# A change to a kernel

A Trainium2 kernel in raw Bass. Each change is traced through the code before it is run; then its result is given, and at the end why.

## The inputs

From the reference program:

~~~python
D_MODEL = 1024
BATCH = 1
SEQ = 256
DEPTH = 1
POOL_WIDTH = D_MODEL // 2
POOL_WINDOWS = (2, 4, 8, 16)
POOL_GROUPS = len(POOL_WINDOWS)
POOL_GC = POOL_WIDTH // POOL_GROUPS
HEAD_DIM = 64
ATTN_HEADS = (D_MODEL // 2) // HEAD_DIM
ATTN_WIDTH = ATTN_HEADS * HEAD_DIM
MOBA_BLOCK = 256
MOBA_TOPK = 3
QUERY_CHUNK = 64
ROPE_THETA = 500000.0
ROT_DIM = HEAD_DIM // 4
N_BRANCH = 2
IN_WIDTH = 2 * POOL_WIDTH + 4 * ATTN_WIDTH + N_BRANCH * D_MODEL
EPS = 1e-6
DEPTH_2 = 2
CHUNK = 64
Q_BLOCK = 128
N_HEADS_SB = 8
N_HEADS_DIFF = 4
N_HEADS_CHUNK = D_MODEL // HEAD_DIM
D_SB = N_HEADS_SB * HEAD_DIM
D_DIFF = N_HEADS_DIFF * 2 * HEAD_DIM
D_MIX = D_SB + D_DIFF
D_IN_EVEN = 3 * D_SB + 3 * D_DIFF
ROT_DIM_2 = HEAD_DIM // 4
LEFT_CHUNKS = 8
BAND = (LEFT_CHUNKS + 1) * CHUNK
REL_CLIP = 128
N_REL = 2 * REL_CLIP + 1
D_FF_DENSE = 2816
N_EXPERTS = 8
TOP_K = 2
D_FF_EXPERT = 3584
RMS_EPS = 1e-6
N_EVEN = (DEPTH_2 + 1) // 2
N_ODD = DEPTH_2 // 2
F32 = jnp.float32
DEPTH_3 = 2
def setup_inputs(seed=0):
    out = dict(first_inputs(seed))
    for name, value in second_inputs(seed + 1).items():
        if name != "x":
            out[name + "_2"] = value
    for name, value in third_inputs(seed + 2).items():
        if name != "x":
            out[name + "_3"] = value
    return out
def setup_inputs(seed=0):
    import zlib
    import numpy as np
    out = dict(_drawn_inputs(seed))
    spreads = {}
    factors = {'b_ada': 2.69,
     'ev_q_norm_2': 3.016,
     'od_attn_norm_2': 2.671,
     'od_q_norm_2': 3.609,
     'od_k_norm_2': 3.009,
     'nsa_pe_k_3': 64.0,
     'nsa_pe_v_3': 4.875,
     'norm_g_3': 3.029,
     'nsa_w_ck1_3': 4.294,
     'nsa_w_ck2_3': 4.076}
    for name, (base, spread) in spreads.items():
        noise = np.random.default_rng([zlib.crc32(name.encode()), seed]).standard_normal(out[name].shape)
        drawn = base * np.exp(spread * noise) if base else spread * noise
        out[name] = jnp.asarray(drawn.astype(out[name].dtype))
    for name, factor in factors.items():
        out[name] = (out[name] * factor).astype(out[name].dtype)
    return out
~~~

## The kernel

This version passes the check below. Parts that the changes do not touch are left out, as marked.

~~~python
from contextlib import ExitStack
import numpy as np
import concourse.bass as bass
from concourse import mybir
F32 = mybir.dt.float32
F32R = mybir.dt.float32r
BF16 = mybir.dt.bfloat16
I32 = mybir.dt.int32
ALU = mybir.AluOpType
ACT = mybir.ActivationFunctionType
AX = mybir.AxisListType
S = 256
TT = S // 128
D = 1024
KD = D // 128
DH = 64
RING = 6
SPLIT = 3
SLOT = 2048
# ... lines 20 to 24 left out
CF = F_EXP // 512
MOE_CHUNKS = 6 * CF
TILE_MAX = 11
NCMP = 15
CPAD = 32
# ... lines 30 to 62 left out
    end = (np.arange(128) % CPAD) * 16 + 31
# ... lines 64 to 82 left out
def build(nc, t):
    ctx = ExitStack()
    with ctx:
        def sb(name, shape, dt=F32):
            return ctx.enter_context(nc.sbuf_tensor(name, shape, dt))
        def sem(name):
            return ctx.enter_context(nc.semaphore(name))
# ... lines 90 to 93 left out
        HTL = sb("HTL", [128, 4, S], F32R)
        P = sb("P", [128, TT, 5120])
        QT = sb("QT", [128, 8, S])
# ... lines 97 to 99 left out
        WH = sb("WH", [128, SPLIT, SLOT], F32R)
        WL = sb("WL", [128, SPLIT, SLOT], F32R)
# ... lines 102 to 110 left out
        ones = sb("ones", [128, 128])
# ... lines 112 to 122 left out
        bank = [ctx.enter_context(nc.psum_tensor(f"bank{b}", [128, 512], F32)) for b in range(8)]
# ... lines 124 to 129 left out
        def row(name):
# ... lines 131 to 135 left out
        stream = []
        def chunk(ap, nk, n):
            assert nk * n <= SLOT
            stream.append((ap, nk, n))
            return len(stream) - 1
        def kcols(w, c0, n, k0=0, nk=KD):
            return w[k0 * 128:(k0 + nk) * 128, c0:c0 + n].rearrange("(k p) n -> p k n", p=128)
        def cols(w, c0, n):
            k = w.shape[0] // 128
            nk = min(k, SLOT // n)
            return [(chunk(kcols(w, c0, n, k0, nk), nk, n), k0, nk) for k0 in range(0, k, nk)]
        def rows_of(w, k0, k):
            return [(chunk(kcols(w, 0, D, a, 2), 2, D), a - k0, 2) for a in range(k0, k0 + k, 2)]
        w = {n: t[n][0] for n in ("w_ada", "w_in", "w_pool_up", "w_attn_up", "w_out", "ev_w_in_2", "ev_w_out_2",
# ... lines 150 to 162 stand in the diff
        c_in2 = [cols(w["ev_w_in_2"], c, 512) for c in in2_order]
        c_out2 = rows_of(w["ev_w_out_2"], 0, KD)
# ... lines 165 to 174 left out
        N0 = len(stream)
# ... lines 176 to 212 left out
        moe_at = {key: c for c, key in enumerate(moe_order)}
        assert len(moe_order) == MOE_CHUNKS and MOE_CHUNKS % RING == 0 and MOE_CHUNKS % SPLIT == 0
        landed = [sem(f"landed{s}") for s in range(RING)]
        hi_made, lo_made = sem("hi_made"), sem("lo_made")
# ... lines 217 to 224 stand in the diff
        ada_in = sem("ada_in")
        small_in = sem("small_in")
        ones_set = sem("ones_set")
        const_set = sem("const_set")
        vec_ready = sem("vec_ready")
        vec_set = sem("vec_set")
        dve_chain = sem("dve_chain")
# ... lines 232 to 246 left out
            def pe(self, pe, ready=lambda i: None):
                for i in range(self.n):
                    ready(i)
                    if i >= 4 and self.split:
                        pe.wait_ge(turn_dve, self.bd + i - 3)
                    elif i >= 4:
                        pe.wait_ge(turn_dve if i % 2 else turn_act, (self.bd if i % 2 else self.ba) + (i - 4) // 2 + 1)
                    for j, (src, _, _) in enumerate(self.items[2 * i:2 * i + 2]):
                        for tt in range(TT):
                            last = nc.tensor.transpose(bank[4 + i % 4][:, j * S + tt * 128:j * S + tt * 128 + 128],
                                                       src(tt), ident[:, :])
                    last.then_inc(turn_ready, 1)
# ... lines 259 to 285 left out
            def wait_tiles(self, eng, n):
                eng.wait_ge(turn_dve, self.bd + -(-n // 2))
        class HeadTransposes:
# ... lines 289 to 296 left out
            def pe(self, pe, first=0, end=None):
                for i in range(first, self.n if end is None else end):
                    key, srcs, _, _ = self.groups[i]
                    if i >= 4:
                        pe.wait_ge(turn_dve if i % 2 else turn_act, (self.bd if i % 2 else self.ba) + (i - 4) // 2 + 1)
                    for j, src in enumerate(srcs):
                        for tt in range(TT):
                            at_ = j * S + (1 - tt if key else tt) * 128
                            last = nc.tensor.transpose(bank[4 + i % 4][:, at_:at_ + 128], src(tt), ident[:, :])
                    last.then_inc(turn_ready, 1)
            def act(self, act, first=0, end=None):
                for i in range(first, self.n if end is None else end, 2):
                    key, _, dest, how = self.groups[i]
# ... lines 310 to 317 left out
            def dve(self, dve, first=0, end=None):
                for i in range(first + 1, self.n if end is None else end, 2):
                    key, _, dest, how = self.groups[i]
# ... lines 321 to 328 left out
            def wait(self, eng):
                eng.wait_ge(turn_act, self.ba + self.na)
                eng.wait_ge(turn_dve, self.bd + self.nd)
            def wait_queries(self, eng):
                eng.wait_ge(turn_act, self.ba + 2)
                eng.wait_ge(turn_dve, self.bd + 2)
        def three(out, x, wt, k, start, stop, check=False):
            nc.tensor.matmul(out, x[0], wt[0][:, k, :], start=start, stop=False, skip_group_check=check)
            nc.tensor.matmul(out, x[0], wt[1][:, k, :], start=False, stop=False, skip_group_check=check)
            return nc.tensor.matmul(out, x[1], wt[0][:, k, :], start=False, stop=stop, skip_group_check=check)
        class Project:
            def __init__(self, jobs, lhs, scale=None):
# ... lines 341 to 368 stand in the diff
                    for tt in range(TT):
                        last = nc.scalar.activation(dest(tt), bank[(2 * c + tt) % 4][:, 0:width], func,
                                                    scale=stat[:, self.scale + tt:self.scale + tt + 1]
                                                    if self.scale is not None else 1.0)
                    last.then_inc(proj_act, 1)
                    if c in beside:
# ... lines 375 to 381 stand in the diff
                        dve.wait_ge(proj_act, self.ba + c + 1)
                        beside[c]()
            def wait(self, eng):
                eng.wait_ge(proj_act, self.ba + len(self.jobs))
        class OutProduct:
# ... lines 387 to 389 left out
            def pe(self, pe, first=True, last_=True, operand=None, closes=False):
                total = self.chunks[-1][1] + self.chunks[-1][2]
                for n, k0, nk in self.chunks:
                    if operand:
                        operand.wait_tiles(pe, k0 + nk - (0 if operand.n > 2 else self.chunks[0][1]))
                    wt = take(pe, n)
                    closing = closes and n == self.chunks[-1][0]
                    order = [(k, half, tt) for k in range(nk) for tt in range(TT) for half in range(2)]
                    if closing:
                        order = [(k, half, tt) for half, tt in PARTS for k in range(nk)]
                    for k, half, tt in order:
                        cut = [x[:, :, half * 512:half * 512 + 512] for x in wt]
                        last = three(self.outs(half, tt)[:, :], self.lhs(k0 + k, tt), cut, k,
                                     first and k0 + k == 0, last_ and k0 + k == total - 1, check=True)
                        if closing and k == nk - 1 and (half, tt) != PARTS[-1]:
# ... lines 405 to 413 stand in the diff
            def __init__(self, units, dv, bias, finish, pe_mask=None, bias_ready=None):
# ... lines 415 to 420 left out
            def pe(self, pe):
                U, G = len(self.units), self.G
                for i in range(U + 3):
                    if i < U:
                        q, k, _ = self.units[i]
                        b = bank[4 + i % 2]
                        if i >= 2:
                            pe.wait_ge(maxed, self.u + i - 1)
                        for t0, (a, n) in enumerate(((0, 128), (128, 256))):
                            last = nc.tensor.matmul(b[:, a:a + n], q[:, a:a + 128], k[:, 128 - 128 * t0:256], start=True,
                                                    stop=not self.pe_mask, skip_group_check=True)
                            if self.pe_mask:
                                last = nc.tensor.matmul(b[:, a:a + 128], identb[:, :], self.pe_mask[:, :], start=False,
                                                        stop=True, skip_group_check=True)
                        last.then_inc(scored, 1)
                    if 2 <= i < U + 2:
                        j = i - 2
                        pe.wait_ge(exped, self.u + j + 1)
                        if j >= 2:
                            pe.wait_ge(copied, self.u + j - 1)
                        for c in range(3):
                            last = nc.tensor.transpose(bank[6 + j % 2][:, c * 128:c * 128 + 128],
                                                       E[j % 3][:, c * 128:c * 128 + 128], ident[:, :])
                        last.then_inc(turned, 1)
                    if i >= 3:
                        j = i - 3
                        g, uu = j // G, j % G
                        pe.wait_ge(copied, self.u + j + 1)
                        if uu == 0 and g >= 2:
                            pe.wait_ge(grouped, self.g + g - 1)
                        v, p, o = self.units[j][2], PT[j % 2], slice(uu * self.dv, (uu + 1) * self.dv)
                        nc.tensor.matmul(bank[g % 2 * 2][:, o], p[:, 0:128], v(0), start=True, stop=True,
                                         skip_group_check=True)
                        nc.tensor.matmul(bank[g % 2 * 2 + 1][:, o], p[:, 128:256], v(1), start=True, stop=False,
                                         skip_group_check=True)
                        nc.tensor.matmul(bank[g % 2 * 2 + 1][:, o], p[:, 256:384], v(0), start=False, stop=True,
                                         skip_group_check=True).then_inc(valued, 1)
# ... lines 458 to 494 left out
            def wait(self, eng):
                eng.wait_ge(grouped, self.g + len(self.units) // self.G)
# ... lines 497 to 519 left out
        def normed(gain, of=None):
            src = O if of is None else of
            return [(lambda tt, k=k: src[:, tt, k * 128:k * 128 + 128], xt_dest(k), gain and col(gain[0], gain[1] + k))
                    for k in range(KD)]
        xt = lambda kt, tt: (XTH[:, kt, tt * 128:tt * 128 + 128], XTL[:, kt, tt * 128:tt * 128 + 128])
        pcol = lambda c0, n: (lambda tt: P[:, tt, c0:c0 + n])
        ss_ready, ms_ready = sem("ss_ready"), sem("ms_ready")
# ... lines 527 to 535 stand in the diff
        roped1 = sem("roped1")
        TQ1 = HeadTransposes(query_pairs(1024, 4, 0, -0.125), key_pairs(1536, 4, 0, odd1))
        d_made, d_copied, y_made, y_gated = sem("d_made"), sem("d_copied"), sem("y_made"), sem("y_gated")
        O_FLAT = O[:, :, :].rearrange("p t n -> p (t n)")
# ... lines 540 to 548 stand in the diff
        XT1 = P[:, :, 3072:4096].rearrange("p t (k s) -> p t k s", s=S)
        def vec_rows(name, i=0, n=8):
            return vec[:, VEC_ROWS[name][0] + i:VEC_ROWS[name][0] + i + n]
# ... lines 552 to 745 left out
        def nsa_finish(dve, g):
# ... lines 747 to 759 left out
            dve.sem_inc(w_made, 1)
# ... lines 761 to 777 left out
        def link(dve, ins):
            counts["dve"] += 1
            ins.then_inc(dve_chain, 1)
            dve.wait_ge(dve_chain, counts["dve"])
        def link_act(act, ins):
            counts["act"] += 1
            ins.then_inc(act_chain, 1)
            act.wait_ge(act_chain, counts["act"])
        def link_pool(pool, ins):
            counts["pool"] += 1
            ins.then_inc(pool_chain, 1)
            pool.wait_ge(pool_chain, counts["pool"])
        def reach(eng, signal, count, n, per_tile=MOE_CHUNKS):
            eng.wait_ge(signal, moe_tiles[eng.engine] * per_tile + count if after_moe(n) else count)
        def take(pe, n):
# ... lines 793 to 798 stand in the diff
            nc.scalar.activation(wh, slot_ap(n, nk, width), ACT.Copy).then_inc(hi_made, 1)
        def split_lo(dve, n, nk, width):
            wh, wl = parts(n, nk, width)
            nc.vector.tensor_tensor(wl, slot_ap(n, nk, width), wh.bitcast(F32), ALU.subtract).then_inc(lo_made, 1)
        def split_until(eng, end):
            start = next_split.get(eng.engine, 0)
            limit = len(stream) if eng.engine in moe_tiles else N0
# ... lines 806 to 821 stand in the diff
            dve.wait_ge(ms_ready, counts["root"])
# ... lines 823 to 833 left out
        def scaled(eng, kind="root"):
            eng.wait_ge(ms_ready, counts[kind])
# ... lines 836 to 842 left out
        def square(act, tt, src, col0=0, to=1):
# ... lines 844 to 858 left out
        def add_to_x(dve, seam, last_part, before=lambda: None, beside=lambda: None):
# ... lines 860 to 940 left out
        def gather(pe, w):
            pe.wait_ge(m_sel, w + 1)
            pe.wait_ge(o_copied, 2)
            for k in range(8):
                for tt in range(TT):
                    last = nc.tensor.matmul(bank[1 + 2 * (k // 4)][:, (k % 4) * 128:(k % 4) * 128 + 128],
                                            O[:, tt, k * 128:k * 128 + 128], MSEL[:, tt, :], start=tt == 0, stop=tt == 1,
                                            skip_group_check=True)
# ... lines 949 to 964 left out
        def moe_hi(act, w, cs):
# ... lines 966 to 977 stand in the diff
        def _(sp):
            def load(n):
                ap, nk, width = stream[n]
                if n >= RING:
                    reach(sp, lo_made, n - RING + 1, n)
                sp.dma_start(slot_ap(n, nk, width), ap).then_inc(landed[n % RING], 16)
# ... lines 984 to 988 left out
            gate, up, down = (t[n][0] for n in ("od_we_gate_2", "od_we_up_2", "od_we_down_2"))
            blocks = rows.rearrange("(w p) n -> w p n", p=128)
            def load_expert(i, e):
                for c, (what, f, half_) in enumerate(moe_order):
                    n = N0 + c
                    sp.wait_ge(lo_made, i * MOE_CHUNKS + (n - RING + 1))
                    if what == "down":
                        k0 = 4 * f + 2 * half_
                        src = down[e, k0 * 128:(k0 + 2) * 128, :].rearrange("e (k p) n -> p (e k) n", p=128)
                    else:
                        nk, width = expert_chunk(n)
# ... lines 1000 to 1002 left out
                    sp.dma_start(slot_ap(n, *expert_chunk(n)), src).then_inc(landed[n % RING], 16)
# ... lines 1004 to 1025 left out
        def _(pool):
# ... lines 1027 to 1043 left out
            pool.wait_ge(const_set, 8)
            def causal():
# ... lines 1046 to 1051 stand in the diff
            pool.wait_ge(ones_set, 10)
            nc.gpsimd.memset(UNSEEN[0:64, 64:128], BIG).then_inc(mask_set, 1)
# ... lines 1054 to 1058 left out
            pool.wait_ge(rel_in, 64)
            for j in range(2):
                bias = P[:, j, 3072:5120].rearrange("p (h b n) -> p h b n", h=8, b=2)
                nc.gpsimd.tensor_tensor(bias[:, :, 0, :], UNSEEN[:, 0:128].unsqueeze(1).to_broadcast([128, 8, 128]),
                                        bias[:, :, 0, :], ALU.subtract).then_inc(rel_set, 1)
# ... lines 1064 to 1079 left out
            pool.sem_inc(y_sent, 16)
            pool.wait_ge(iota_set, 2)
            for half_ in range(2):
                pool.wait_ge(x_half, 4 * 3 + 2 * half_ + 2)
                nc.gpsimd.tensor_copy(O[:, :, 512 * half_:512 * half_ + 512],
                                      X[:, :, 512 * half_:512 * half_ + 512]).then_inc(o_copied, 1)
# ... lines 1086 to 1120 left out
            pool.sem_inc(all_sent, 1)
# ... lines 1122 to 1153 left out
        def _(act):
            act.dma_start(O[0:NVEC_IN, 1, 0:128], t["vec"]).then_inc(vec_in, 16)
# ... lines 1156 to 1175 stand in the diff
                    for k in range(2 * i, 2 * i + 2):
                        out = XTH[:, k, :] if dest is XTH else XT1[:, k // 4, k % 4, :]
# ... lines 1178 to 1205 stand in the diff
            AUP1.splits(act)
            act.wait_ge(gate_ps, 1)
            for half_ in range(2):
                nc.scalar.activation(GATE[:, 512 * half_:512 * half_ + 512], bank[half_][:, :], ACT.Copy).then_inc(gate_set, 1)
            TM1.act(act)
            TM1.wait(act)
            for j in range(2):
                for b in range(2):
                    act.dma_start(P[:, j, 3072:5120].rearrange("p (h b n) -> p h b n", h=8, b=2)[:, :, b, :],
                                  t["rel"][:, 8 * j:8 * j + 8, 128 * (1 - b):128 * (1 - b) + 128]).then_inc(rel_in, 16)
# ... lines 1216 to 1234 left out
            def st_write(key, ins):
                counts["act"] += 1
                written[key] = counts["act"]
                ins.then_inc(act_chain, 1)
# ... lines 1239 to 1266 left out
            for f, (c0, n) in enumerate(ff):
# ... lines 1268 to 1271 left out
                for tt in range(TT):
                    nc.scalar.activation(HID[:, f % 2, tt, 0:n], gate_bank(f, tt)[:, 0:n], ACT.Silu,
                                         scale=stat[:, tt:tt + 1]).then_inc(ffn_silu, 1)
# ... lines 1275 to 1287 left out
            nc.scalar.activation(RH, RW[:, :, :], ACT.Copy).then_inc(r_hi, 1)
# ... lines 1289 to 1294 left out
            nc.scalar.activation(LGT, bank[0][0:NEXP, 0:S], ACT.Copy).then_inc(lg_out, 1)
# ... lines 1296 to 1303 left out
            with act.Fori(0, tiles) as w:
                def hidden_hi(f):
                    act.wait_ge(m_T, w * CF + (f + 1))
                    nc.scalar.activation(MHT[f % 2][0], bank[4 + f % 2][:, :], ACT.Copy).then_inc(m_Th, 1)
                done = SPLIT
                for j, (f0, f1) in enumerate(pairs_):
# ... lines 1310 to 1316 stand in the diff
                        nc.scalar.activation(MHID[:, f % 2, 0, :], bank[f % 2][:, :], ACT.Silu).then_inc(m_silu, 1)
                    if j:
                        for f in range(*pairs_[j - 1]):
                            hidden_hi(f)
                moe_hi(act, w, range(done, moe_at["up", LAST, pieces(LAST) - 1] + SPLIT))
                done = moe_at["up", LAST, pieces(LAST) - 1] + SPLIT
                gathered_hi(act, w + 1)
# ... lines 1324 to 1330 stand in the diff
            next_split[act.engine] = N0 + SPLIT
            norm_act(act, 4, T6)
# ... lines 1333 to 1347 left out
            def block_hi(i, j):
# ... lines 1349 to 1351 left out
                nc.scalar.activation(XBH, block_tiles(i, j), ACT.Copy).then_inc(c_hi, 1)
# ... lines 1353 to 1355 left out
            def hidden_copy(i):
                act.wait_ge(c_hT, i + 1)
                nc.scalar.activation(CHT[i], bank[6 + i][:, 0:256], ACT.Copy).then_inc(c_hTh, 1)
# ... lines 1359 to 1380 left out
            nc.scalar.activation(X[:, 0, :], O[:, 0, :], ACT.Copy, scale=stat[:, 0:1]).then_inc(x_done, 1)
        @block.vector
        def _(dve):
# ... lines 1384 to 1392 stand in the diff
            scaled(dve)
            for tt in range(TT):
                nc.vector.tensor_scalar(XN[:, tt, :], X[:, tt, :], stat[:, tt:tt + 1], None, ALU.mult).then_inc(xn_set, 1)
            dve.wait_ge(vec_ready, 2)
# ... lines 1397 to 1415 stand in the diff
                        for k in range(2 * i, 2 * i + 2):
                            last = nc.vector.tensor_scalar(XT1[:, k // 4, k % 4, :], bank[4 + i][:, k % 2 * S:k % 2 * S + S],
                                                           SCALE[:, k:k + 1], SHIFT[:, k:k + 1], ALU.mult, ALU.add)
# ... lines 1419 to 1426 stand in the diff
            def pooled():
# ... lines 1428 to 1437 left out
            def angles():
# ... lines 1439 to 1459 left out
                        link(dve, last)
# ... lines 1461 to 1476 stand in the diff
                    if i < 3:
# ... lines 1478 to 1488 left out
            dve.wait_ge(gate_set, 2)
# ... lines 1490 to 1668 left out
            with dve.Fori(0, tiles) as w:
# ... lines 1670 to 1674 left out
                def hidden_lo(f):
                    dve.wait_ge(m_Th, w * CF + (f + 1))
                    nc.vector.tensor_tensor(MHT[f % 2][1], bank[4 + f % 2][:, :], MHT[f % 2][0].bitcast(F32),
                                            ALU.subtract).then_inc(m_Tl, 1)
                done = SPLIT + 2
                for j, (f0, f1) in enumerate(pairs_):
                    last_gate = moe_at["gate", j, pieces(j) - 1]
# ... lines 1682 to 1690 left out
                    last_up = moe_at["up", j, pieces(j) - 1]
# ... lines 1692 to 1698 stand in the diff
                        nc.vector.tensor_tensor(MHID[:, f % 2, 1, :], bank[2 + f % 2][:, :], MHID[:, f % 2, 0, :],
                                                ALU.mult).then_inc(m_mul, 1)
                gathered_lo(dve, w + 1)
# ... lines 1702 to 1708 stand in the diff
            next_split[dve.engine] = N0 + SPLIT
# ... lines 1710 to 1717 left out
            def forget():
                dve.wait_ge(f_ln, 1)
                nc.vector.scalar_tensor_tensor(out=FX, in0=FX, scalar=0.0, in1=FA, op0=ALU.min,
                                               op1=ALU.subtract).then_inc(f_log, 1)
# ... lines 1722 to 1855 left out
        def _(pe):
            pe.wait_ge(vec_in, 16)
# ... lines 1858 to 1894 stand in the diff
                TQ1.pe(pe)
            def differences():
                pe.wait_ge(band_in, 32)
                pe.wait_ge(proj_act, P1.ba + 4)
                TQ1.wait(pe)
                for g in range(4):
                    out = bank[4 + g // 2][:, 256 * (g % 2):256 * (g % 2) + 256]
                    nc.tensor.matmul(out, P[:, 0, g * 128:g * 128 + 128], BAND[:, g, 0:256], start=True, stop=False,
                                     skip_group_check=True)
# ... lines 1904 to 1906 left out
            def mixed_groups():
                pe.wait_ge(d_copied, 1)
                for tt in range(TT):
                    for g in range(4):
                        last = nc.tensor.matmul(bank[6 + tt][:, g * 128:g * 128 + 128],
# ... lines 1912 to 1918 stand in the diff
            A1.pe(pe)
# ... lines 1920 to 1936 stand in the diff
            pe.wait_ge(gate_set, 2)
            OUT1.pe(pe, operand=TM1, closes=True)
# ... lines 1939 to 1949 left out
            for i in range(8):
# ... lines 1951 to 1956 left out
                nc.tensor.matmul(z[:, 256:384], k[:, 0:128], q[:, 128:256], start=False, stop=True,
                                 skip_group_check=True).then_inc(st_z, 1)
            for i in range(11):
                if i < 8:
# ... lines 1961 to 1963 left out
                    nc.tensor.matmul(r[:, 128:256], neg_ones[:, :], e[:, 256:384], start=False, stop=True,
                                     skip_group_check=True)
                    nc.tensor.matmul(r[:, 256:384], neg_tri[:, :], e[:, 256:384], start=False, stop=True,
                                     skip_group_check=True).then_inc(st_r, 1)
# ... lines 1968 to 2248 left out
~~~

## The check

Each version is built for the chip and then run in the instruction-level simulator with its race detector on. The run must end, and the outputs must be finite and agree with the reference within bounds. A version can fail by a data race, a semaphore race, a deadlock, NaN or inf, wrong values, a read of memory that it has not written, or a refusal by the build. The simulator fills memory that was never written with NaN and refuses most reads of bytes that still belong to an earlier tile.

## Change 1, to the kernel above

~~~diff
--- before.py
+++ after.py
@@ -150,13 +150,25 @@
                                   "ev_w_gate_2", "ev_w_up_2", "ev_w_down_2", "od_w_qkv_2", "od_w_out_2",
                                   "od_router_2", "fox_w_in_3", "fox_w_out_3", "nsa_w_in_3", "nsa_w_ck1_3",
                                   "nsa_w_ck2_3", "nsa_w_cv1_3", "nsa_w_cv2_3", "nsa_w_out_3")}
-        def ada_chunks(i):
-            return [(chunk(kcols(w["w_ada"], D * i, D, a, 2), 2, D), a, 2) for a in range(0, KD, 2)]
-        c_scale = ada_chunks(1)
-        c_shift = [cols(w["w_ada"], 512 * i, 512) for i in range(2)]
         in1_order = [1024, 1536, 2048, 0, 512, 2560, 3072, 3584, 4096, 4608]
-        c_in1 = [cols(w["w_in"], c, 512) for c in in1_order]
-        c_gate1 = ada_chunks(2)
+        ada = {}
+        def ada_half(kind, h):
+            for n, k0, nk in cols(w["w_ada"], {"scale": D, "shift": 0}[kind] + 512 * h, 512):
+                ada[n] = kind, h, k0, nk
+        def in1_half(c, half_):
+            return chunk(kcols(w["w_in"], in1_order[c], 512, 4 * half_, 4), 4, 512), 4 * half_, 4
+        def ada_gate(a):
+            ada[chunk(kcols(w["w_ada"], 2 * D, D, a, 2), 2, D)] = "gate", 0, a, 2
+        c_in1 = [[] for _ in in1_order]
+        for h in range(2):
+            ada_half("scale", h)
+            ada_half("shift", h)
+            for c in range(2):
+                c_in1[c].append(in1_half(c, h))
+        for c in range(2, 10):
+            c_in1[c] = cols(w["w_in"], in1_order[c], 512)
+            if c in (4, 5, 6, 7):
+                ada_gate(2 * (c - 4))
         c_pup, c_aup = rows_of(w["w_pool_up"], 0, 4), rows_of(w["w_attn_up"], 0, 4)
         c_out1 = rows_of(w["w_out"], 0, KD)
         in2_order = [1536, 2048, 0, 512, 1024, 2560]
@@ -217,8 +229,16 @@
         consumed = sem("consumed")
         def slot_ap(n, nk, width):
             return ring[:, n % RING, 0:nk * width].rearrange("p (k n) -> p k n", k=nk)
+        def order_of(n):
+            return n - sum(a < n for a in ada)
+        def beyond(n, count):
+            end = n + 1
+            while count and end < len(stream):
+                count -= end not in ada
+                end += 1
+            return end
         def parts(n, nk, width):
-            return [x[:, n % SPLIT, 0:nk * width].rearrange("p (k n) -> p k n", k=nk) for x in (WH, WL)]
+            return [x[:, order_of(n) % SPLIT, 0:nk * width].rearrange("p (k n) -> p k n", k=nk) for x in (WH, WL)]
         def after_moe(n):
             return n >= N0
         vec_in = sem("vec_in")
@@ -341,28 +361,31 @@
                 self.jobs, self.lhs, self.scale = jobs, lhs, scale
                 self.ba = base["proj_act"]
                 base["proj_act"] += len(jobs)
-            def pe(self, pe, operand, beside={}):
-                for c, (chunks, width, _, _) in enumerate(self.jobs):
-                    if c in beside:
+            def pe(self, pe, operand, beside={}, by_parts=0):
+                steps = [(c, part) for part in range(2) for c in range(by_parts)]
+                steps += [(c, part) for c in range(by_parts, len(self.jobs)) for part in range(len(self.jobs[c][0]))]
+                for c, part in steps:
+                    chunks, width, _, _ = self.jobs[c]
+                    if part == 0 and c in beside:
                         beside[c]()
-                    if c >= 2:
+                    if part == 0 and c >= 2:
                         pe.wait_ge(proj_act, self.ba + c - 1)
-                    for part, (n, k0, nk) in enumerate(chunks):
-                        if (c, part) in beside:
-                            beside[c, part]()
-                        wt = take(pe, n)
-                        order = [(tt, k) for tt in range(TT) for k in range(nk)]
-                        if c == 0:
-                            order = [(tt, k) for k in range(nk) for tt in range(TT)]
-                        for tt, k in order:
-                            if c == 0 and tt == 0:
-                                operand.wait_tiles(pe, k0 + k + 1)
-                            last = three(bank[(2 * c + tt) % 4][:, 0:width], self.lhs(k0 + k, tt), wt, k,
-                                         k0 + k == 0, k0 + k == KD - 1, check=True)
-                        last.then_inc(consumed, 1)
+                    n, k0, nk = chunks[part]
+                    if (c, part) in beside:
+                        beside[c, part]()
+                    wt = take(pe, n)
+                    order = [(tt, k) for tt in range(TT) for k in range(nk)]
+                    if c == 0:
+                        order = [(tt, k) for k in range(nk) for tt in range(TT)]
+                    for tt, k in order:
+                        if c == 0 and tt == 0:
+                            operand.wait_tiles(pe, k0 + k + 1)
+                        last = three(bank[(2 * c + tt) % 4][:, 0:width], self.lhs(k0 + k, tt), wt, k,
+                                     k0 + k == 0, k0 + k == KD - 1, check=True)
+                    last.then_inc(consumed, 1)
             def act(self, act, beside={}, during={}):
                 for c, (chunks, width, dest, func) in enumerate(self.jobs):
-                    split_until(act, chunks[-1][0] + SPLIT)
+                    split_until(act, beyond(chunks[-1][0], SPLIT - 1))
                     if c in during:
                         during[c]()
                     used(act, chunks[-1][0])
@@ -375,7 +398,7 @@
                         beside[c]()
             def dve(self, dve, beside={}, during={}):
                 for c, (chunks, _, _, _) in enumerate(self.jobs):
-                    split_until(dve, chunks[-1][0] + SPLIT)
+                    split_until(dve, beyond(chunks[-1][0], SPLIT - 1))
                     if c in during:
                         during[c]()
                     if c in beside:
@@ -405,9 +428,9 @@
                             last.then_inc(self.part_ps, 1)
                     last.then_inc(consumed, 1)
             def early_splits(self, eng):
-                split_until(eng, self.chunks[-1][0] + SPLIT - 1)
+                split_until(eng, beyond(self.chunks[-1][0], SPLIT - 2))
             def splits(self, eng):
-                split_until(eng, self.chunks[-1][0] + SPLIT)
+                split_until(eng, beyond(self.chunks[-1][0], SPLIT - 1))
             def wait(self, eng):
                 used(eng, self.chunks[-1][0])
         class Attention:
@@ -527,9 +550,9 @@
         x_ready, squared, x_half, y_half, x_done, o_copied, out_ps = (
             sem("norm_" + x) for x in ("x", "squared", "half", "y_half", "done", "copied", "out_ps"))
         PARTS = ((0, 0), (0, 1), (1, 0), (1, 1))
-        band_in, rel_in, c_hi0, c_lo0 = sem("band_in"), sem("rel_in"), sem("c_hi0"), sem("c_lo0")
-        ada_rows, ada_cols, ada_set, xn_set = sem("ada_rows"), sem("ada_cols"), sem("ada_set"), sem("xn_set")
-        gate_rows, gate_ps, gate_set = sem("gate_rows"), sem("gate_ps"), sem("gate_set")
+        band_in, rel_in = sem("band_in"), sem("rel_in")
+        ada_cols, ada_set, xn_set = sem("ada_cols"), sem("ada_set"), sem("xn_set")
+        gate_ready, gate_ps, gate_set = sem("gate_ready"), sem("gate_ps"), sem("gate_set")
         T1 = Transposes([(lambda tt, k=k: XN[:, tt, k * 128:k * 128 + 128], xt_dest(k), None) for k in range(KD)], split=True)
         P1 = Project([(c_in1[i], 512, pcol(in1_order[i], 512), {512: ACT.Silu, 2560: ACT.Silu}.get(in1_order[i], ACT.Copy)
                        if in1_order[i] < 3072 else ACT.Sigmoid) for i in range(10)], xt)
@@ -540,9 +563,9 @@
         BAND = O_FLAT[:, 0:1536].rearrange("p (g n) -> p g n", g=4)
         GRP = O_FLAT[:, 1536:2048].rearrange("p (g n) -> p g n", g=4)
         C = vec[:, VEC_ROWS["c"][0]:VEC_ROWS["c"][0] + 8]
-        C_PARTS = HTL[:, 0, 0:16].rearrange("p (k m) -> p k m", m=2)
-        ADA_ROWS = [P[0:2, i, 0:D] for i in range(2)]
-        GATE_ROWS = QT[:, 4:8, :].rearrange("p k s -> p (k s)")
+        ADA_SUM = {(kind, h): P[:, i, 512 * h:512 * h + 512] for i, kind in enumerate(("scale", "shift")) for h in range(2)}
+        ADA_GATE = QT[:, 4:8, :].rearrange("p k s -> p (k s)")
+        ada_summed, gate_zero, gate_bias = sem("ada_summed"), sem("gate_zero"), sem("gate_bias")
         SCALE, SHIFT = stat[:, 8:16], stat[:, 16:24]
         LATE = O[0:NVEC - NVEC_IN, 1, 128:256]
         late_in = sem("late_in")
@@ -793,6 +816,22 @@
             _, nk, width = stream[n]
             reach(pe, lo_made, n + 1, n)
             return parts(n, nk, width)
+        def accumulate(dve, n):
+            kind, h, k0, nk = ada[n]
+            acc = ADA_GATE if kind == "gate" else ADA_SUM[kind, h]
+            last_ = kind != "gate" and k0 + nk == KD
+            for k in range(nk):
+                wk, ck = slot_ap(n, *stream[n][1:])[:, k, :], C[:, k0 + k:k0 + k + 1]
+                if k0 + k == 0 and kind != "gate":
+                    ins = nc.vector.tensor_scalar(acc, wk, ck, None, ALU.mult)
+                else:
+                    ins = nc.vector.scalar_tensor_tensor(out=acc, in0=wk, scalar=ck, in1=acc, op0=ALU.mult, op1=ALU.add)
+                if k < nk - 1 or not last_:
+                    link(dve, ins)
+            if last_:
+                ins.then_inc(ada_summed, 1)
+                dve.wait_ge(ada_summed, 2 * h + (1 if kind == "scale" else 2))
+            dve.sem_inc(lo_made, 1)
         next_split = {}
         def split_hi(act, n, nk, width):
             wh = parts(n, nk, width)[0]
@@ -806,16 +845,20 @@
             for n in range(start, min(end, limit)):
                 _, nk, width = stream[n]
                 if eng.engine == mybir.EngineType.Activation:
-                    reach(eng, landed[n % RING], 16 * (n // RING + 1), n, 16 * MOE_CHUNKS // RING)
-                    if n >= SPLIT:
-                        reach(eng, consumed, n - SPLIT + 1, n)
-                    split_hi(eng, n, nk, width)
+                    if n not in ada:
+                        reach(eng, landed[n % RING], 16 * (n // RING + 1), n, 16 * MOE_CHUNKS // RING)
+                        if order_of(n) >= SPLIT:
+                            reach(eng, consumed, order_of(n) - SPLIT + 1, n)
+                        split_hi(eng, n, nk, width)
+                elif n in ada:
+                    eng.wait_ge(landed[n % RING], 16 * (n // RING + 1))
+                    accumulate(eng, n)
                 else:
-                    reach(eng, hi_made, n + 1, n)
+                    reach(eng, hi_made, order_of(n) + 1, n)
                     split_lo(eng, n, nk, width)
                 next_split[eng.engine] = n + 1
         def used(eng, n):
-            reach(eng, consumed, n + 1, n)
+            reach(eng, consumed, order_of(n) + 1, n)
         def inverse_roots(dve, view, width):
             counts["root"] = counts.get("root", 0) + 1
             nc.vector.tensor_scalar(view, view, 1.0 / width, EPS, ALU.mult, ALU.add).then_inc(ss_ready, 1)
@@ -966,12 +1009,12 @@
             for c in cs:
                 n = N0 + c
                 act.wait_ge(landed[n % RING], w * (16 * MOE_CHUNKS // RING) + 16 * (n // RING + 1))
-                act.wait_ge(consumed, w * MOE_CHUNKS + (n - SPLIT + 1))
+                act.wait_ge(consumed, w * MOE_CHUNKS + (order_of(n) - SPLIT + 1))
                 split_hi(act, n, *expert_chunk(n))
         def moe_lo(dve, w, cs):
             for c in cs:
                 n = N0 + c
-                dve.wait_ge(hi_made, w * MOE_CHUNKS + (n + 1))
+                dve.wait_ge(hi_made, w * MOE_CHUNKS + (order_of(n) + 1))
                 split_lo(dve, n, *expert_chunk(n))
         block = ctx.enter_context(nc.Block())
         @block.sync
@@ -1046,6 +1089,7 @@
                 nc.gpsimd.affine_select(out=UNSEEN[:, 0:128], in_=UNSEEN[:, 0:128], compare_op=ALU.is_ge, fill=BIG, base=0,
                                         pattern=[[-1, 128]], channel_multiplier=1).then_inc(mask_set, 1)
             causal()
+            nc.gpsimd.memset(ADA_GATE, 0.0).then_inc(gate_zero, 1)
             A1.wait(pool)
             nc.gpsimd.memset(ZEROS, 0.0).then_inc(zeros_set, 1)
             nc.gpsimd.memset(UNSEEN[:, 0:128], 0.0).then_inc(ones_set, 1)
@@ -1156,20 +1200,12 @@
             act.dma_start(LATE[0:24, :], t["b_ada"].rearrange("a (r p) -> (a r) p", p=128)).then_inc(late_in, 16)
             act.dma_start(LATE[24:32, :], t["g_norm"].rearrange("a (r p) -> (a r) p", p=128)).then_inc(late_in, 16)
             act.dma_start(LATE[32:40, :], t["g_final"].rearrange("(r p) -> r p", p=128)).then_inc(late_in, 16)
-            act.dma_start(GATE_ROWS[2:3, :], t["b_ada"][:, 2 * D:3 * D]).then_inc(small_in, 16)
             act.dma_start(small[:, :], t["small"][0:NSM].partition_broadcast(128)).then_inc(small_in, 16)
             act.dma_start(co[:, :], t["co"]).then_inc(small_in, 16)
             with nc.allow_non_contiguous_dma(reason="256 positions"):
                 act.dma_start(posi[:, :], t["positions_2"].rearrange("b (t p) -> p (b t)", p=128)).then_inc(small_in, 16)
-            act.wait_ge(vec_set, 1)
-            nc.scalar.activation(C_PARTS[:, :, 0], C, ACT.Copy).then_inc(c_hi0, 1)
-            split_until(act, c_scale[1][0])
             rms_act(act, XN)
-            split_until(act, c_shift[1][0][0] + 1)
-            used(act, c_scale[-1][0])
-            for h in range(2):
-                nc.scalar.activation(ADA_ROWS[0][:, 512 * h:512 * h + 512], bank[h][0:2, :], ACT.Copy).then_inc(ada_rows, 1)
-            split_until(act, c_shift[1][1][0] + 1)
+            split_until(act, c_in1[0][0][0] + 1)
             def x_columns(i):
                 act.wait_ge(turn_ready, T1.b + i + 1)
                 for dest in (XTH, XT1) if i % 2 == 0 else (XTH,):
@@ -1178,28 +1214,20 @@
                         last = nc.scalar.activation(out, bank[4 + i][:, k % 2 * S:k % 2 * S + S], ACT.Identity,
                                                     bias=SHIFT[:, k:k + 1], scale=SCALE[:, k:k + 1])
                 last.then_inc(turn_act, 1)
-            def shift_row(h):
-                used(act, c_shift[h][-1][0])
-                nc.scalar.activation(ADA_ROWS[1][:, 512 * h:512 * h + 512], bank[2 + h][0:2, :], ACT.Copy).then_inc(ada_rows, 1)
-            shift_row(0)
-            split_until(act, c_in1[0][0][0] + 1)
             act.wait_ge(ada_set, 2)
             x_columns(0)
-            shift_row(1)
             x_columns(1)
-            split_until(act, c_in1[0][0][0] + 2)
-            act.wait_ge(ada_set, 3)
+            split_until(act, c_in1[0][1][0] + 1)
+            act.wait_ge(ada_set, 4)
             x_columns(2)
             x_columns(3)
+            act.wait_ge(gate_zero, 1)
+            act.dma_start(ADA_GATE[0:1, :], t["b_ada"][:, 2 * D:3 * D]).then_inc(gate_bias, 16)
             act.dma_start(BAND, t["band"]).then_inc(band_in, 16)
             act.dma_start(GRP, t["w_pool_grp"][0].rearrange("g c d -> c g d")).then_inc(band_in, 16)
             P1.act(act, {3: lambda: TQ1.act(act)})
             A1.act(act)
             TY1.act(act)
-            split_until(act, c_gate1[-1][0] + SPLIT)
-            used(act, c_gate1[-1][0])
-            act.wait_ge(small_in, 64)
-            nc.scalar.activation(GATE_ROWS[0:2, 0:512], bank[6][0:2, :], ACT.Copy).then_inc(gate_rows, 1)
             TA1.act(act)
             act.dma_start(GAIN, t["g_final"].partition_broadcast(128)).then_inc(gfin_in, 16)
             UP1.splits(act)
@@ -1310,7 +1338,7 @@
                     last_gate = moe_at["gate", j, pieces(j) - 1]
                     moe_hi(act, w, range(done, last_gate + SPLIT))
                     done = last_gate + SPLIT
-                    act.wait_ge(consumed, w * MOE_CHUNKS + (N0 + last_gate + 1))
+                    act.wait_ge(consumed, w * MOE_CHUNKS + (order_of(N0) + last_gate + 1))
                     if j:
                         act.wait_ge(m_mul, w * CF + f0)
                     for f in range(f0, f1):
@@ -1324,7 +1352,7 @@
                 moe_hi(act, w, range(done, MOE_CHUNKS - 2))
                 hidden_hi(CF - 1)
                 moe_hi(act, w, range(MOE_CHUNKS - 2, MOE_CHUNKS + 2))
-                act.wait_ge(consumed, w * MOE_CHUNKS + (N0 + MOE_CHUNKS))
+                act.wait_ge(consumed, w * MOE_CHUNKS + (order_of(N0) + MOE_CHUNKS))
                 act.wait_ge(y_sent, 16 * w + 16)
                 nc.scalar.activation(MY[:, 0:512], bank[6][:, :], ACT.Copy, scale=MG).then_inc(m_ya, 1)
                 moe_hi(act, w, [MOE_CHUNKS + 2])
@@ -1384,9 +1412,7 @@
             dve.wait_ge(vec_ready, 1)
             link(dve, nc.vector.tensor_copy(vec[:, 0:NVEC_IN], bank[7][:, 0:NVEC_IN]))
             dve.sem_inc(vec_set, 1)
-            dve.wait_ge(c_hi0, 1)
-            nc.vector.tensor_tensor(C_PARTS[:, :, 1], C, C_PARTS[:, :, 0].bitcast(F32), ALU.subtract).then_inc(c_lo0, 1)
-            split_until(dve, c_scale[1][0])
+            split_until(dve, 1)
             dve.wait_ge(ada_in, 16 * TT)
             dve.sem_inc(x_ready, TT)
             rms(dve)
@@ -1397,19 +1423,19 @@
             nc.vector.tensor_copy(vec[:, NVEC_IN:NVEC], bank[7][:, NVEC_IN:NVEC]).then_inc(vec_set, 1)
             dve.wait_ge(vec_set, 2)
             link(dve, nc.vector.tensor_tensor(vec_rows("g_final"), vec_rows("g_final"), vec_rows("ev_attn"), ALU.mult))
-            split_until(dve, c_shift[1][0][0] + 1)
-            dve.wait_ge(ada_cols, 1)
-            link(dve, nc.vector.scalar_tensor_tensor(out=SCALE, in0=bank[0][:, 0:KD], scalar=1.0, in1=vec_rows("b_ada", 8),
-                                                     op0=ALU.add, op1=ALU.add))
-            nc.vector.tensor_tensor(SCALE, SCALE, vec_rows("g_norm"), ALU.mult).then_inc(ada_set, 1)
-            split_until(dve, c_shift[1][1][0] + 1)
             for h in range(2):
-                if h == 0:
-                    split_until(dve, c_in1[0][0][0] + 1)
-                dve.wait_ge(ada_cols, 2 + h)
-                nc.vector.tensor_tensor(SHIFT[:, 4 * h:4 * h + 4], bank[2 + h][:, 0:4], vec_rows("b_ada", 4 * h, 4),
+                split_until(dve, c_in1[0][h][0])
+                out = bank[4 * h]
+                dve.wait_ge(ada_cols, 2 * h + 1)
+                scale_h = SCALE[:, 4 * h:4 * h + 4]
+                link(dve, nc.vector.scalar_tensor_tensor(out=scale_h, in0=out[:, 0:4], scalar=1.0,
+                                                         in1=vec_rows("b_ada", 8 + 4 * h, 4), op0=ALU.add, op1=ALU.add))
+                nc.vector.tensor_tensor(scale_h, scale_h, vec_rows("g_norm", 4 * h, 4), ALU.mult).then_inc(ada_set, 1)
+                dve.wait_ge(ada_cols, 2 * h + 2)
+                nc.vector.tensor_tensor(SHIFT[:, 4 * h:4 * h + 4], bank[4 * h + 1][:, 0:4], vec_rows("b_ada", 4 * h, 4),
                                         ALU.add).then_inc(ada_set, 1)
-                dve.wait_ge(ada_set, 2 + h)
+                dve.wait_ge(ada_set, 2 + 2 * h)
+                split_until(dve, c_in1[0][h][0] + 1)
                 for i in range(2 * h, 2 * h + 2):
                     dve.wait_ge(turn_act, T1.ba + i + 1)
                     if i % 2:
@@ -1419,8 +1445,10 @@
                         link(dve, last)
                     nc.vector.tensor_tensor(XTL[:, 2 * i:2 * i + 2, :], XT1[:, i // 2, i % 2 * 2:i % 2 * 2 + 2, :],
                                             XTH[:, 2 * i:2 * i + 2, :].bitcast(F32), ALU.subtract).then_inc(turn_dve, 1)
-                split_until(dve, c_in1[0][0][0] + 1 + h)
-            dve.wait_ge(small_in, 64)
+                if h == 0:
+                    split_until(dve, c_in1[1][0][0] + 1)
+            dve.wait_ge(gate_bias, 16)
+            dve.wait_ge(small_in, 48)
             def keys1():
                 rope(dve, P[:, :, 1536:2048], cos0, sin0, 8, TT)
                 dve.sem_inc(roped1, 1)
@@ -1461,16 +1489,14 @@
                 last.then_inc(cs_ang, 1)
             P1.dve(dve, {0: lambda: rope(dve, P[:, :, 1024:1536], cos0, sin0, 8, TT), 1: keys1,
                          3: lambda: TQ1.dve(dve), 5: pooled, 6: angles, 7: pool_gated})
+            dve.sem_inc(gate_ready, 1)
             P1.wait(dve)
             A1.dve(dve)
             A1.wait(dve)
             last = nc.vector.tensor_tensor(O[:, :, 0:512], O[:, :, 0:512], P[:, :, 2560:3072], ALU.mult)
             last.then_inc(gated1, 1)
             TY1.dve(dve)
-            split_until(dve, c_gate1[-1][0] + SPLIT - 1)
             TA1.dve(dve)
-            used(dve, c_gate1[-1][0])
-            nc.vector.tensor_copy(GATE_ROWS[0:2, 512:1024], bank[7][0:2, :]).then_inc(gate_rows, 1)
             for s, (stage, c0) in enumerate(((UP1, 3072), (AUP1, 4096))):
                 stage.splits(dve)
                 for i, (half, tt) in enumerate(PARTS):
@@ -1692,7 +1718,7 @@
                     moe_lo(dve, w, range(done, last_up + SPLIT))
                     done = last_up + SPLIT
                     dve.wait_ge(m_silu, w * CF + f1)
-                    dve.wait_ge(consumed, w * MOE_CHUNKS + (N0 + last_up + 1))
+                    dve.wait_ge(consumed, w * MOE_CHUNKS + (order_of(N0) + last_up + 1))
                     for f in range(f0, f1):
                         if f >= 2:
                             dve.wait_ge(m_T, w * CF + (f - 1))
@@ -1702,7 +1728,7 @@
                 moe_lo(dve, w, range(done, MOE_CHUNKS - 2))
                 hidden_lo(CF - 1)
                 moe_lo(dve, w, range(MOE_CHUNKS - 2, MOE_CHUNKS + 2))
-                dve.wait_ge(consumed, w * MOE_CHUNKS + (N0 + MOE_CHUNKS))
+                dve.wait_ge(consumed, w * MOE_CHUNKS + (order_of(N0) + MOE_CHUNKS))
                 dve.wait_ge(y_sent, 16 * w + 16)
                 nc.vector.tensor_scalar(MY[:, 512:1024], bank[7][:, :], MG, None, ALU.mult).then_inc(m_yd, 1)
                 moe_lo(dve, w, [MOE_CHUNKS + 2])
@@ -1858,37 +1884,22 @@
             pe.wait_ge(const_set, N_CONST)
             nc.tensor.transpose(bank[7][:, 0:NVEC_IN], O[0:NVEC_IN, 1, 0:128],
                                 ident[0:NVEC_IN, 0:NVEC_IN]).then_inc(vec_ready, 1)
-            pe.wait_ge(c_lo0, 1)
-            def ada_products(chunks, banks):
-                for n, k0, nk in chunks:
-                    wt = take(pe, n)
-                    for k in range(nk):
-                        for half_, out in enumerate(banks):
-                            for part in wt:
-                                last = nc.tensor.matmul(out[0:2, :], C_PARTS[:, k0 + k, :],
-                                                        part[:, k, 512 * half_:512 * half_ + 512],
-                                                        start=k0 + k == 0 and part is wt[0],
-                                                        stop=k0 + k == KD - 1 and part is wt[1], skip_group_check=True)
-                    last.then_inc(consumed, 1)
-            def ada_columns(row, k0, n, out, count):
-                pe.wait_ge(ada_rows, count)
-                for k in range(n):
-                    last = nc.tensor.matmul(out[:, k:k + 1], ADA_ROWS[row][:, (k0 + k) * 128:(k0 + k) * 128 + 128],
-                                            ones[0:2, 0:1], start=True, stop=True, skip_group_check=True)
+            def ada_columns(kind, h, out):
+                pe.wait_ge(ada_summed, 2 * h + (1 if kind == "scale" else 2))
+                for m in range(4):
+                    last = nc.tensor.matmul(out[:, m:m + 1], ADA_SUM[kind, h][:, 128 * m:128 * m + 128], ones[:, 0:1],
+                                            start=True, stop=True, skip_group_check=True)
                 last.then_inc(ada_cols, 1)
-            ada_products(c_scale[0:1], bank[0:2])
             pe.wait_ge(late_in, 48)
             nc.tensor.transpose(bank[7][:, NVEC_IN:NVEC], LATE, ident[0:NVEC - NVEC_IN, 0:NVEC - NVEC_IN]).then_inc(vec_ready, 1)
-            ada_products(c_scale[1:2], bank[0:2])
             pe.wait_ge(xn_set, 2)
             T1.pe(pe, lambda i: pe.wait_ge(vec_set, 2) if i == 3 else None)
-            ada_products(c_scale[2:], bank[0:2])
-            ada_products(c_shift[0], bank[2:3])
-            ada_columns(0, 0, 8, bank[0], 2)
-            ada_products(c_shift[1][0:1], bank[3:4])
-            ada_columns(1, 0, 4, bank[2], 3)
-            ada_products(c_shift[1][1:], bank[3:4])
-            ada_columns(1, 4, 4, bank[3], 4)
+            ada_columns("scale", 0, bank[0])
+            ada_columns("shift", 0, bank[1])
+            def other_columns():
+                T1.wait_tiles(pe, 4)
+                ada_columns("scale", 1, bank[4])
+                ada_columns("shift", 1, bank[5])
             def heads1():
                 pe.wait_ge(roped1, 1)
                 pe.wait_ge(proj_act, P1.ba + 2)
@@ -1912,7 +1923,7 @@
                                                 scr[:, 256 * g + 128 * tt:256 * g + 128 * tt + 128], GRP[:, g, :], start=True,
                                                 stop=True, skip_group_check=True)
                 last.then_inc(y_made, 1)
-            P1.pe(pe, T1, {4: heads1, 6: differences, 8: mixed_groups})
+            P1.pe(pe, T1, {(0, 1): other_columns, 4: heads1, 6: differences, 8: mixed_groups}, 2)
             P1.wait(pe)
             TQ1.wait(pe)
             pe.wait_ge(y_gated, 1)
@@ -1920,17 +1931,16 @@
             A1.wait(pe)
             pe.wait_ge(y_gated, 1)
             TY1.pe(pe)
-            ada_products(c_gate1, bank[6:8])
             pe.wait_ge(gated1, 1)
             TY1.wait(pe)
             TA1.pe(pe)
             UP1.pe(pe, closes=True)
             TA1.wait(pe)
-            pe.wait_ge(gate_rows, 2)
+            pe.wait_ge(gate_ready, 1)
             AUP1.pe(pe, closes=True)
             pe.wait_ge(up_used, 4)
             for half_ in range(2):
-                last = nc.tensor.matmul(bank[half_][:, :], ones[0:3, :], GATE_ROWS[0:3, 512 * half_:512 * half_ + 512],
+                last = nc.tensor.matmul(bank[half_][:, :], ones[:, :], ADA_GATE[:, 512 * half_:512 * half_ + 512],
                                         start=True, stop=True)
             last.then_inc(gate_ps, 1)
             TM1.pe(pe, lambda i: pe.wait_ge(merged, 2 if i < 2 else 4))
~~~

### Trace

1. Hunks in order.
 - Stream: `ada_chunks` gives way to `ada_half`, `in1_half`, `ada_gate`; dict `ada` marks 12 chunks.
 - `order_of`, `beyond`; WH/WL slot becomes `order_of(n) % SPLIT`.
 - `Project.pe` gains `by_parts`; `split_until` ends use `beyond`; OutProduct likewise.
 - Semaphores: `c_hi0`, `c_lo0`, `ada_rows`, `gate_rows` go; `gate_ready`, `ada_summed`, `gate_zero`, `gate_bias` come.
 - Buffers: ADA_SUM in P[:, i, 0:1024], ADA_GATE in QT[:, 4:8].
 - `accumulate` on Vector; `split_until`, `used` and the MoE counts use `order_of`.
 - Pool zeroes ADA_GATE. ACT loses the bias DMA, the C copy and the row copies, and gains a bias DMA into row 0.
 - Vector loses the `c_hi0`/`c_lo0` step; SCALE/SHIFT are made by halves from banks 0, 1, 4, 5.
 - PE loses `c_lo0` and `ada_products`; `ada_columns` sums with `ones`; the gate matmul takes 128 rows.

2. Stream numbers. `cols(..., 512)` gives nk = 4, so two chunks each. Scale half 0 is 0,1; shift half 0 is 2,3; c0 is 4, c1 is 5; scale half 1 is 6,7; shift 8,9; c0 is 10, c1 is 11; c2 12,13; c3 14,15; c4 16,17, gate 18; c5 19,20, gate 21; c6 22,23, gate 24; c7 25,26, gate 27; c8 28,29; c9 30,31. The total is 32; before it was 4 + 4 + 20 + 4 = 32. N0 is unmoved.

3. Do counts agree? `lo_made` is raised for every chunk: by `split_lo`, or by `dve.sem_inc(lo_made, 1)` after a wait on the last accumulation. `hi_made` and `consumed` count only the others, and their waits use `order_of`. For n = 11, order 3, ACT needs `consumed` >= 1, which PE gives after chunk 4. For MoE, `order_of(n)` is n - 12 throughout, so slots and counts shift together. Closed by `reach(eng, hi_made, order_of(n) + 1, n)`.

4. Can the ring stall? Chunk 10 loads at `lo_made` >= 5, that is after chunks 0-3 are accumulated and 4 is split. ACT does `split_until(act, 5)` before `ada_set`, and Vector splits 4 before its tile loop. ACT's later `split_until(act, 11)` handles 5, then waits for 10; SP needs nothing from ACT beyond 4 for it. PE takes 4, 5, 10, 11 through `by_parts=2`, orders 0-3, the order of `consumed`. `beyond(17, 2)` passes 18 and ends at 21; `beyond(26, 2)` passes 27 and ends at 30. No cycle appears.

5. Is the accumulation arithmetic right? The first trip (k = 0) writes acc = w*c; the others add. Each is linked through `dve_chain`, or at k = 7 waits on `ada_summed`, which reaches 1, 2, 3, 4 for scale 0, shift 0, scale 1, shift 1. PE's `ada_columns` waits for the same numbers, and a matmul with `ones[:, 0:1]` sums the partitions. The scalar C[:, k:k+1] is a legal [P, 1] operand.

6. Who writes ADA_GATE first? Pool memsets it, `gate_zero` admits ACT's DMA to row 0, and `gate_bias` 16 is waited by Vector before P1.dve reaches gate chunk 18. `gate_ready` follows all four chunks, whose accumulations are linked. `ones[:, :]` over 128 rows adds the bias once. QT[:, 4:8] held the bias row early in the old code too, so it is reserved that long. `small_in` has three DMAs left, 48, as waited.

7. Do the new PSUM uses collide? Half 0 columns go to banks 0 and 1. P1's first matmul into bank 0 waits `operand.wait_tiles(pe, 1)`, that is `turn_dve`, raised after Vector has read both banks. Half 1 goes to banks 4 and 5, after `T1.wait_tiles(pe, 4)`: `turn_dve` at 2 means that both ACT and Vector have finished with these banks. They close.

8. What waits went with the removed PE block? Formerly `pe.wait_ge(c_lo0, 1)` stood after the first transpose into `bank[7][:, 0:NVEC_IN]`. `c_lo0` was raised by Vector after `link(dve, nc.vector.tensor_copy(vec[:, 0:NVEC_IN], bank[7][:, 0:NVEC_IN]))`. Now PE runs: the first transpose, `.then_inc(vec_ready, 1)`, `pe.wait_ge(late_in, 48)`, then `nc.tensor.transpose(bank[7][:, NVEC_IN:NVEC], LATE, ...)`.

9. Does `late_in` order the second transpose after Vector's copy? Its three DMAs stand on ACT directly after the `vec_in` DMA, with no wait between them, so 48 can be reached with no act of Vector. `const_set` is waited before the first transpose, and if it comes last both transposes issue back to back. `vec_set` 1 is raised after the copy, but the printed PE lines wait only for `vec_set` 2, inside `T1.pe` at i == 3, later than this transpose. `xn_set` also comes later.

10. Are different columns enough? Vector reads columns 0 to NVEC_IN - 1 while PE writes columns from NVEC_IN on, both in bank 7 and both starting at partition 0. The Trainium skill's PSUM page states that a TensorE write and a VectorE access to one bank and quadrant collide even at disjoint columns, and that software must guard by bank. Thus the two accesses form an unordered bank conflict. The later T1 transpose into bank 7 is guarded; this one is not.

11. Other removed waits: ACT's `vec_set` 1 guarded only the C copy, now gone; Vector's own use of C follows `link`. ADA_SUM in P columns 0:1024 is read by PE before c = 3 overwrites columns 0:512, as PE's columns come before `P1.pe` (half 0) and in the (0, 1) step (half 1). XN's location is in lines left out.

12. Weighing: the counts, ring and arithmetic hold. The fault that stands is step 9, met near the start: PE's LATE transpose into bank 7 has lost its order after Vector's copy out of bank 7. A race detector that works by ordering and by bank should report it; one that needs a true overlap might miss it if the LATE DMAs land late. The forecast is a data race.

Verdict before the run: it fails with a data race (chance of passing: 17 in 100).

### Result

The version failed with a data race.

~~~text
PsumBankConflict: PSUM bank conflict (core 0): PE WRITE(bank7) and the earlier DVE READ(bank7) both use PSUM bank 7, partitions 0-31, and nothing orders them: the earlier instruction is DVE instruction #1 and engine PE is only synchronized with DVE instructions through #0.
Prior Instruction I-2733 : DVE TensorCopy wait:S[vec_ready]>=1 out=[dt.float32@vec_set:[[132, 128], [1, 92]]] in=[dt.float32@bank7_set:[[512, 128], [1, 92]]]  update:S[dve_chain]++1
Current Instruction I-5071 :  PE Matmult wait:S[late_in]>=48 out=[dt.float32@bank7_set+92:[[512, 128], [1, 40]]] in=[dt.float32@ident_set:[[128, 40], [1, 40]], dt.float32@O_set+1152:[[2048, 40], [1, 128]]] start_tensor_calc=True stop_tensor_calc=True is_transpose=True tile_size=(64, 128) tile_position=(0, 0)  update:S[vec_ready]++1
~~~

## Trying a fix

Steps 8 to 10 found this. DVE instruction #1, I-2733, is the copy of bank7 columns 0 to 91; I-5071 writes 40 columns from 92 after `late_in` alone. PE knows DVE only through #0. `vec_set` 1 follows the linked copy, so waiting for it restores the lost order.

~~~diff
--- before.py
+++ after.py
@@ -1892,4 +1892,5 @@
                 last.then_inc(ada_cols, 1)
             pe.wait_ge(late_in, 48)
+            pe.wait_ge(vec_set, 1)
             nc.tensor.transpose(bank[7][:, NVEC_IN:NVEC], LATE, ident[0:NVEC - NVEC_IN, 0:NVEC - NVEC_IN]).then_inc(vec_ready, 1)
             pe.wait_ge(xn_set, 2)
~~~

Vector raises `vec_set` 1 only after `link` has waited for the copy, and needs only `vec_ready` 1 to get there, so no cycle arises. The second increment follows `vec_ready` 2, hence this wait. No count changes. The first run stopped early, so a hidden fault may show: the location of XN against ADA_SUM and other waiters on `small_in` rest on left-out lines. The printed ring, bank and count orders seem to hold, so passing is likelier. Chance of passing: 77 in 100.

The patched version passed the check.

The run bears out the cause: with the one wait added, no bank conflict shows and nothing hidden behind it fails. XN's place and other waiters on `small_in`, left open in the forecast as resting on left-out lines, brought no failure. The patched version was not run on a chip. The patch cures the fault and keeps the whole change; it only puts the LATE transpose after Vector's copy again. The bank rule forbids the two to overlap, so some order between them is needed.

## Why change 1 failed

The deciding rule is in the message and on the Trainium skill's PSUM page, which agree: engines conflict by bank and 32-partition quadrant, even at disjoint columns. Before the change `pe.wait_ge(c_lo0, 1)`, meant for C_PARTS, also protected these lines. On a chip an overlap raises `PSUM_COLLISION`, and the skill says colliding readers mostly get wrong data. Whether the two overlap in time there was not tried.

The trace in hindsight. The forecast was right. Step 9 decided it, prepared by step 8's listing of the wait that left with the removed block and completed by step 10's rule on disjoint columns.

Step 5 is too wide: its account of k = 0 and k = 7 holds for scale and shift only. The gate chunks add from k = 0 on, onto the zeros and the bias row, and are linked at k = 7 too, as `kind != "gate"` in `accumulate` shows.

Recounted: 32 chunks, 12 of them in `ada`; `order_of(11)` is 3; `beyond(17, 2)` is 21; `beyond(26, 2)` is 30; `small_in` needs 48.

The message answers step 12's doubt by its wording: this detector reports by ordering ("nothing orders them"). Whether the two also overlapped in this run is not shown. Step 6's reservation of QT[:, 4:8] and step 11's XN rested partly on left-out lines.

To carry over. When a semaphore wait is removed, list every earlier access that it also ordered, not only those that it was written for, and find what still orders each one that conflicts with later work. Between two engines in PSUM, compare by bank and quadrant, not by columns.
